# A change to a kernel

A Trainium2 kernel in raw Bass. Each change is traced through the code before it is run; then its result is given, and at the end why.

## The inputs

From the reference program:

~~~python
D_MODEL = 1024
BATCH = 1
SEQ = 512
DEPTH = 2
N_A = max(1, DEPTH // 2)
N_B = DEPTH - N_A
HGRN_HEADS = 8
HGRN_DK = D_MODEL // HGRN_HEADS
HGRN_DV = D_MODEL // HGRN_HEADS
HGRN_FDIM = HGRN_HEADS * HGRN_DK
HGRN_CHUNK = 16
SB_HEADS = 8
SB_HEAD_DIM = 128
SB_DIM = SB_HEADS * SB_HEAD_DIM
SB_QBLOCK = 128
PEER_HEADS = 4
PEER_NKEYS = 128
PEER_N = PEER_NKEYS * PEER_NKEYS
PEER_DK = 256
PEER_TOPK = 16
PEER_TOKEN_BLOCK = 128
NORM_EPS = 1e-6
DEPTH_2 = 1
CONV_CH = 512
CONV_WIDTH = 31
N_HEADS = 8
N_KV_HEADS = 2
HEAD_DIM = 64
WINDOW = 128
ATTN_BLOCK = 128
N_GROUPS = 4
EXPERTS_PER_GROUP = 8
N_EXPERTS = N_GROUPS * EXPERTS_PER_GROUP
EXPERT_TOP_K = 2
D_FF_EXPERT = 512
MOE_BLOCK = 128
Q_DIM = N_HEADS * HEAD_DIM
KV_DIM = N_KV_HEADS * HEAD_DIM
IN_COLS = 2 * CONV_CH + Q_DIM + 2 * KV_DIM + 2 * D_MODEL
_drawn_inputs = setup_inputs
def setup_inputs(seed=0):
    out = dict(first_inputs(seed))
    for name, value in second_inputs(seed + 1).items():
        if name != "x":
            out[name + "_2"] = value
    return out
def setup_inputs(seed=0):
    import zlib
    import numpy as np
    out = dict(_drawn_inputs(seed))
    spreads = {}
    factors = {'norm_mix_g': 3.157,
     'norm_ffn_g': 3.292,
     'hgrn_onorm_g': 2.845,
     'kv_ada_b': 3.149,
     'kv_norm_g': 3.787,
     'ln_conv_g_2': 2.969,
     'ln_conv_b_2': 3.198,
     'sinks_2': 3.951,
     'b_expert_2': 9.667,
     'b_group_2': 3.629}
    for name, (base, spread) in spreads.items():
        noise = np.random.default_rng([zlib.crc32(name.encode()), seed]).standard_normal(out[name].shape)
        drawn = base * np.exp(spread * noise) if base else spread * noise
        out[name] = __import__('jax').numpy.asarray(drawn.astype(out[name].dtype))
    for name, factor in factors.items():
        out[name] = (out[name] * factor).astype(out[name].dtype)
    return out
~~~

## The kernel

This version passes the check below. Parts that the changes do not touch are left out, as marked.

~~~python
import concourse.bass as bass
from concourse import mybir
from contextlib import ExitStack
F32 = mybir.dt.float32
I32 = mybir.dt.int32
U32 = mybir.dt.uint32
ALU = mybir.AluOpType
ACT = mybir.ActivationFunctionType
AXIS_X = mybir.AxisListType.X
P = 128
D = 1024
SEQ = 512
TT = SEQ // P
KD = D // P
# ... lines 15 to 24 left out
def build_program(nc, A, out):
    ctx = ExitStack()
    with ctx:
        sems = {}
        def sem(name):
            if name not in sems:
                sems[name] = ctx.enter_context(nc.semaphore(name))
            return sems[name]
        REG = TT * D
        layout, at = {}, 0
        for name, words in (("h", REG), ("w0", REG), ("w1", REG), ("moda", 6 * D), ("r0", REG), ("r1", REG),
# ... lines 36 to 38 left out
                            ("tiny", 384)):
# ... lines 40 to 44 left out
        def mem(name, off, *dims, parts=(0, P), dt=None):
            pat, step = [], 1
            for d in reversed(dims):
                if isinstance(d, tuple):
                    pat.append([d[0], d[1]])
                    step = d[0] * d[1]
                else:
                    pat.append([step, d])
                    step *= d
            ap = bass.AP(arena, parts[0] * WORDS + layout[name] + off, [[WORDS, parts[1]]] + pat[::-1])
            return ap if dt is None else ap.bitcast(dt)
# ... lines 56 to 120 left out
        def load_weight(eng, i):
            src, dst = stream[i], wslot(i)
            if i in (marks["attn_out0"], marks["attn_out1"]):
                dst = dst.rearrange("p k n -> p (k n)").rearrange("p (j n) -> p j n", n=D)
                for a in range(2):
                    eng.dma_start(dst[64 * a:64 * a + 64], src[a]).then_inc(w_ready(i), 16)
# ... lines 127 to 133 left out
            eng.dma_start(dst, src).then_inc(w_ready(i), 16)
# ... lines 135 to 146 left out
        def w_arrived(pe, i):
            same = [j for j in range(i % 2, i + 1, 2) if (j in BESIDE_GATHERS) == (i in BESIDE_GATHERS)]
            n = len(same) + sum(c in same for c in (marks["attn_out0"], marks["attn_out1"]))
            pe.wait_ge(w_ready(i), 16 * n)
        ENG = ("pe", "act", "dve", "pool")
        def enter(eng, n):
            if n:
                for e in ENG:
                    eng.wait_ge(sem(f"left_{e}"), n)
        def leave(eng, who):
            eng.drain().then_inc(sem(f"left_{who}"), 1)
        chained = {"dve": 0, "act": 0, "pool": 0}
        def linker(eng, who):
            def link(ins):
                chained[who] += 1
                ins.then_inc(sem(f"chain_{who}"), 1)
                eng.wait_ge(sem(f"chain_{who}"), chained[who])
            return link
# ... lines 165 to 171 left out
        MODC = lambda n, k=0, w=1: mem("tiny", dict(shkv=0, sckv=8, sh1=16, sc1=24, sh1_0=64, sc1_0=72)[n] + k, w)
        GAINC = lambda n, k=0, w=KD: mem("tiny", dict(sckv=32, sc1=40, sc1_0=80)[n] + k, w)
# ... lines 174 to 176 left out
        ONC = lambda h: mem("tiny", 96 + h, 1)
        def setup_sp(sp):
# ... lines 179 to 181 left out
            for j in range(FIRST_CHUNKS):
                mod_load(sp, j)
        def setup_pool(pool):
            link = linker(pool, "pool")
# ... lines 186 to 228 left out
        def setup_act(act):
# ... lines 230 to 241 left out
            act.activation(mem("tiny", 104, KD), mem("tiny", 48, KD), ACT.Silu).then_inc(sem("c_silu"), 1)
# ... lines 243 to 245 left out
        def setup_dve(dve):
            dve.wait_ge(sem("turned_columns"), 1)
            dve.tensor_copy(mem("tiny", 0, 104), bank(0, 0, 104)).then_inc(sem("columns"), 1)
            dve.wait_ge(sem("columns"), 1)
            dve.tensor_tensor(mem("cols", COL_L0, 8), mem("tiny", 56, 8), mem("tiny", 88, 8), ALU.subtract)\
               .then_inc(sem("lb"), 1)
            dve.wait_ge(sem("c_silu"), 1)
            dve.tensor_copy(mem("tiny", 128, KD, 32), mem("tiny", 104, (1, KD), (0, 32))).then_inc(sem("c_silu"), 1)
# ... lines 254 to 256 left out
        def setup_pe(pe):
# ... lines 258 to 260 left out
            pe.wait_ge(sem("c_silu"), 2)
# ... lines 262 to 293 left out
        def ring_filled(eng, n):
            eng.wait_ge(sem(f"ring{n % NR}"), 16 * PAIR * (n // NR + 1))
# ... lines 296 to 301 left out
        TURNED = lambda t, *dims: mem("tiny", 256 + (t % 2) * NSEL, *(dims or (NSEL,)))
        E1 = lambda t, o, *dims: mem("chunk_causal", (t % 2) * NSEL + o, *dims)
        ROWS_V = lambda t, c, n=1: mem("tiny", 128 + (t % 2) * NSEL + c, n, dt=U32)
# ... lines 305 to 329 left out
            link(last)
            yield
            for g in range(Q2):
                last = dve.max_index(I(g, 8), V(g, 8), SC_REST(g))
            link(last)
            yield
            C1 = lambda h: mem("t", h * 256, 256)
            link(dve.tensor_tensor(mem("t", 0, PH, PK, PK), small(O_V, (2 * PK, PH), (1, PK), (0, PK)),
                                   small(O_V + PK, (2 * PK, PH), (0, PK), (1, PK)), ALU.add))
            dve.tensor_copy(small(O_IF, Q2 * PK), small(O_I, Q2 * PK, dt=U32))
            B = lambda h, o: small(O_BEST + h * PK + o, 8)
            Fl = lambda h, o: small(O_FLAT + h * PK + o, 8, dt=U32)
            for h in range(PH):
                last = dve.max(B(h, 0), C1(h))
            link(last)
            yield
            for h in range(PH):
                dve.max_index(Fl(h, 0), B(h, 0), C1(h))
                last = dve.match_replace(C1(h), B(h, 0), C1(h), -3e38)
            link(last)
            yield
            for h in range(PH):
                last = dve.max(B(h, 8), C1(h))
            link(last)
            gate = par_small(O_GATE, t, PH, PK)
            dve.tensor_tensor(gate, small(O_BEST, PH, PK), small(O_BEST, (PK, PH), (0, PK)), ALU.subtract)\
               .then_inc(sem("best"), 1)
            for h in range(PH):
                last = dve.max_index(Fl(h, 8), B(h, 8), C1(h))
            link(last)
            yield
            dve.tensor_single_scalar(small(O_A, NSEL, dt=U32), small(O_FLAT, NSEL, dt=U32), 4, ALU.logical_shift_right)
            link(dve.tensor_single_scalar(small(O_B, NSEL, dt=U32), small(O_FLAT, NSEL, dt=U32), PK - 1, ALU.bitwise_and))
            dve.tensor_copy(small(O_AF, NSEL), small(O_A, NSEL, dt=U32))
            link(dve.tensor_copy(small(O_BF, NSEL), small(O_B, NSEL, dt=U32)))
            oh = (mem("t", 0, NSEL, PK), mem("t", 0, PH, PK, PK))
            for o_sel, o_out, which in ((O_AF, O_E1, 0), (O_BF, O_E2, 1)):
                link(dve.tensor_tensor(oh[0], small(o_sel, (1, NSEL), (0, PK)), mem("iota", 0, (0, NSEL), (1, PK)), ALU.is_equal))
                link(dve.tensor_tensor(oh[1], oh[1], small(O_IF + which * PK, (2 * PK, PH), (0, PK), (1, PK)), ALU.mult))
                link(dve.tensor_reduce(small(o_out, NSEL) if which else E1(t, 0, NSEL), oh[0], AXIS_X, ALU.add))
                if which == 0:
                    yield
            link(dve.scalar_tensor_tensor(E1(t, 0, NSEL), E1(t, 0, NSEL), float(NKEYS), small(O_E2, NSEL),
                                          ALU.mult, ALU.add))
            if l:
                link(dve.tensor_scalar(E1(t, 0, NSEL), E1(t, 0, NSEL), float(l * NKEYS * NKEYS), None, ALU.add))
            dve.tensor_copy(par_small(O_IDX, t, NSEL, dt=U32), E1(t, 0, NSEL)).then_inc(sem("experts"), 1)
            yield
        U_TAB, V_TAB = (A[n].rearrange("l n d -> (l n) d") for n in ("peer_u", "peer_v"))
        G2 = lambda t, n0=0, n=D: mod((MOD0, MOD1)[t // TT]["g2"], n0, n)
        ACC, XB0 = 4, 6
        TURN = lambda t: (ACC, XB0)[t % 2]
        def gather_pool(pool, v, t, s):
            if s == 0:
                pool.wait_ge(sem("rows_v" if v else "experts"), t + 1)
            if (v, t, s) == (0, 0, 0):
                pool.wait_ge(sem("a_pe"), a_pe(0, "sc3"))
            for p in range(GR // PAIR):
                n = PAIR_NO[v, t, s, p]
                ring_free(pool, n)
                for k in range(PAIR):
                    q = p * PAIR + k
                    at = ROWS_V(t, q * NS + s) if v else par_small(O_IDX + s * GR + q, t, 1, dt=U32)
                    pool.indirect_dma_start(RING(n, k), None, (U_TAB, V_TAB)[v], bass.IndirectOffsetOnAxis(ap=at, axis=0))\
                        .then_inc(sem(f"ring{n % NR}"), 16)
        def dots_dve(dve, t, s):
            if s == 0:
                dve.wait_ge(sem("x_copied"), t + 1)
            for p in range(GR // PAIR):
                n = PAIR_NO[0, t, s, p]
                ring_filled(dve, n)
                for k in range(PAIR):
                    row = RING(n, k)
                    last = dve.tensor_tensor_reduce(out=row, in0=row, in1=bank(XB0, 0, D), scale=1.0, scalar=0.0,
                                                    op0=ALU.mult, op1=ALU.add,
                                                    accum_out=par_small(O_HID + s * GR + p * PAIR + k, t, 1))
                last.then_inc(sem("u_used"), 1)
        U_ALL = lambda t: (t + 1) * NS * (GR // PAIR)
        V_ALL = lambda t: (t + 1) * NS
        def x_copy_dve(dve, t):
# ... lines 410 to 416 stand in the diff
                dve.wait_ge(sem("b_dve"), b_dve(t >= TT + 2, f"xn{t % 2}"))
            else:
                dve.wait_ge(sem("a_dve"), a_dve(t >= 2, f"xn{t % 2}"))
            dve.tensor_copy(bank(XB0, 0, D), mem("r0", t % TT * D, D)).then_inc(sem("x_copied"), 1)
        def gelu_act(act, t):
            act.wait_ge(sem("u_used"), U_ALL(t))
            act.activation(par_small(O_W, t, NSEL), par_small(O_HID, t, NSEL), ACT.Gelu).then_inc(sem("gelu"), 1)
        def gate_exp_act(act, t):
            gate = par_small(O_GATE, t, NSEL)
            act.wait_ge(sem("best"), t + 1)
            act.activation(gate, gate, ACT.Exp).then_inc(sem("gate_exp"), 1)
        def weights_dve(dve, t, link):
            gate = par_small(O_GATE, t, PH, PK)
            dve.wait_ge(sem("gate_exp"), t + 1)
            link(dve.tensor_reduce(small(O_SUM, PH), gate, AXIS_X, ALU.add))
            link(dve.reciprocal(small(O_SUM, PH), small(O_SUM, PH)))
            link(dve.tensor_tensor(gate, gate, small(O_SUM, (1, PH), (0, PK)), ALU.mult))
            dve.wait_ge(sem("gelu"), t + 1)
            dve.tensor_tensor(par_small(O_W, t, NSEL), par_small(O_W, t, NSEL), par_small(O_GATE, t, NSEL), ALU.mult)\
               .then_inc(sem("weights"), 1)
        def turned_pe(pe, t, b, src):
            for g in range(GR):
                for k in range(GR):
                    last = pe.matmul(bank(b, g * NS, NS, parts=(32 * k, 32)), lhsT=mem("ident", 32 * g, 32),
                                     rhs=src(k), start=True, stop=True)
            return last
        def turn_rows_pe(pe, t):
            pe.wait_ge(sem("experts"), t + 1)
            if t >= 2:
                pe.wait_ge(sem("acc_used"), t - t % 2)
            turned_pe(pe, t, ACC + t % 2, lambda k: E1(t, k, (GR, NS))).then_inc(sem("turn_rows"), 1)
        def turn_rows_dve(dve, t):
            dve.wait_ge(sem("turn_rows"), t + 1)
            dve.tensor_copy(ROWS_V(t, 0, NSEL), bank(ACC + t % 2, 0, NSEL)).then_inc(sem("rows_v"), 1)
        def turn_pe(pe, t):
            pe.wait_ge(sem("weights"), t + 1)
            if t % 2 == 0:
                pe.wait_ge(sem("rows_v"), t + 1)
            if t % 2:
                pe.wait_ge(sem("u_used"), U_ALL(t))
            turned_pe(pe, t, TURN(t), lambda k: par_small(O_W + k, t, (GR, NS))).then_inc(sem("turn_mm"), 1)
        def turn_dve(dve, t):
            dve.wait_ge(sem("turn_mm"), t + 1)
            dve.tensor_copy(TURNED(t), bank(TURN(t), 0, NSEL)).then_inc(sem("turned"), 1)
        def spread_dve(dve, t, q):
            dve.wait_ge(sem("turned"), t + 1)
            g = 4 * t + q
            if g >= 2:
                dve.wait_ge(sem("v_used"), 4 * (g - 1))
            dve.tensor_tensor(SPREAD(q, GR, GR, 32), mem("tiny", 256 + (t % 2) * NSEL + 4 * q, (NS, GR), (1, GR), (0, 32)),
                              mem("cols", 72, (0, GR), (0, GR), (1, 32)), ALU.mult).then_inc(sem("spread"), 1)
        def sum_pe(pe, t, s):
            if s == 0 and t:
                pe.wait_ge(sem("acc_used"), t)
            if s % 4 == 0:
                pe.wait_ge(sem("spread"), t * 4 + s // 4 + 1)
            pairs = [PAIR_NO[1, t, s, p] for p in range(GR // PAIR)]
            for n in pairs:
                ring_filled(pe, n)
            for half in range(2):
                for g in range(GR):
                    last = pe.matmul(bank(ACC + half, 0, 512, parts=(32 * g, 32)),
                                     lhsT=mem("t", D + (s // 4 % 2) * 512 + (g * GR + s % 4) * 32, 32),
                                     rhs=RING(pairs[g // PAIR], g % PAIR)[:, half * 512:(half + 1) * 512],
                                     start=s == 0, stop=s == NS - 1, skip_group_check=True)
            last.then_inc(sem("v_used"), 1)
        def finish_dve(dve, t, link):
            dve.wait_ge(sem("v_used"), V_ALL(t))
            if t == 0:
                dve.wait_ge(sem("row_g2"), 16)
            link(dve.tensor_tensor(bank(ACC, 0, D), bank(ACC, 0, D), G2(t), ALU.mult))
            dve.tensor_tensor(H(t % TT), H(t % TT), bank(ACC, 0, D), ALU.add).then_inc(sem("acc_used"), 1)
        four = lambda name: [f"{name}{i}" for i in range(4)]
        XN = lambda t: mem("r0", t * D, D)
        CHUNKS = ([("sh1_0", h) for h in range(2)] + [("sc1_0", h) for h in range(2)]
                  + [(n, h) for n in ("g1_0", "sh2_0", "sc2_0", "g2_0", "shkv", "sckv", "sh1", "sc1", "g1", "sh2", "sc2", "g2") for h in range(2)])
        NCHUNK = len(CHUNKS)
        ROW_NAMES = ["g1_0", "sh2_0", "sc2_0", "g2_0", "g1", "sh2", "sc2", "g2"]
        SIX = ["sh1", "sc1", "g1", "sh2", "sc2", "g2"]
# ... lines 496 to 502 stand in the diff
        def mod_source(j):
            n, h = CHUNKS[j]
            if n in ("shkv", "sckv"):
                return w_cols(kva, 1024 * ("shkv", "sckv").index(n) + 512 * h), None
            l, at = (0, SIX.index(n[:-2])) if n[-2:] == "_0" else (1, SIX.index(n))
            return w_cols(ada[l], 1024 * at + 512 * h), A["ada_b"][l:l + 1, 1024 * at + 512 * h:1024 * at + 512 * h + 512]
        FIRST_CHUNKS = 4
        MOD_W = lambda j: mem(("r5", "r6", "r3", "r2")[j] if j < FIRST_CHUNKS else ("r5", "r6")[j % 2], 0, KD, 512)
        MOD_ACC = lambda j: mem("r0", 2 * D + 512 * (j % 2), 512)
        MOD_ROW = lambda j: mem(("r0", "r1")[j // 2 % 2], 3 * D + 512 * (j % 2), 512, parts=(0, 1))
        MOD_GAIN = lambda j: mem("r1", D * (CHUNKS[j][0] == "sc2") + 512 * CHUNKS[j][1], 512, parts=(0, 1))
        C_COLS = lambda k: mem("tiny", 128 + 32 * k, 32)
        C_COL = lambda k: mem("tiny", 104 + k, 1)
        FIRST_OF_32 = mem("cols", 121, 1)
        def mod_load(eng, j):
            eng.dma_start(MOD_W(j), mod_source(j)[0]).then_inc(sem(f"mod_w{j % 2}" if j >= FIRST_CHUNKS else f"mod_first{j}"), 16)
        def mod_arrived(eng, j):
            if j >= FIRST_CHUNKS:
                eng.wait_ge(sem(f"mod_w{j % 2}"), 16 * ((j - FIRST_CHUNKS) // 2 + 1))
# ... lines 522 to 527 stand in the diff
                if i % 2 and n[-2:] == "_0" and i in ROW_NO:
                    for c in (i - 1, i):
                        mod_stored(pool, c)
                    pool.dma_start(mod(MOD0[n[:-2]]), mod_rows[ROW_NO[i] // 2:ROW_NO[i] // 2 + 1, :].broadcast_to([P, D]))\
                        .then_inc(sem("row_g2" if n == "g2_0" else "row_in"), 16)
                i = j - 4
# ... lines 534 to 545 stand in the diff
                .then_inc(sem(f"mod_stored{i % 4}"), 16)
        def mod_stored(eng, j):
            eng.wait_ge(sem(f"mod_stored{j % 4}"), 16 * sum(i <= j and i % 4 == j % 4 for i in ROW_NO))
        def mods_stored(eng):
# ... lines 550 to 555 stand in the diff
                dve.wait_ge(sem("mod_part"), sum(BY_PE[:j + 1]))
                dve.tensor_copy(MOD_ACC(j), bank(6 + j % 2)).then_inc(sem("mod_acc"), 1)
                return
            mod_arrived(dve, j)
            link(dve.tensor_scalar(MOD_ACC(j), MOD_W(j)[:, 0, :], C_COL(0), None, ALU.mult))
            for k in range(1, KD):
                ins = dve.scalar_tensor_tensor(MOD_ACC(j), MOD_W(j)[:, k, :], C_COL(k), MOD_ACC(j), ALU.mult, ALU.add)
                if k < KD - 1:
                    link(ins)
            ins.then_inc(sem("mod_acc"), 1)
        def mod_parts_pe(pe, j):
            if not BY_PE[j]:
# ... lines 568 to 581 stand in the diff
            if j in ROW_NO:
                last = pe.matmul(bank(4 + j % 2, 0, 512, parts=(0, 1)), lhsT=over, rhs=MOD_ACC(j), start=True, stop=True)
            else:
                for m in range(4):
                    last = pe.matmul(bank(4 + j % 2, m, 1), lhsT=MOD_ACC(j)[:, m * P:(m + 1) * P], rhs=over, start=True, stop=True)
            last.then_inc(sem("mod_mm"), 1)
        def mod_out_dve(dve, j, link):
            n, h = CHUNKS[j]
            is_scale = n[:2] == "sc"
            dve.wait_ge(sem("mod_mm"), j + 1)
            if is_scale and j in ROW_NO:
                dve.wait_ge(sem("gains_in"), 16)
            if j in ROW_NO:
                dve.wait_ge(sem(f"mod_bias{j % 4}"), 16 * sum(i <= j and i % 4 == j % 4 for i in ROW_NO))
                ins = dve.scalar_tensor_tensor(MOD_ROW(j), bank(4 + j % 2, 0, 512, parts=(0, 1)), float(is_scale), MOD_ROW(j),
                                               ALU.add, ALU.add)
                if is_scale:
                    link(ins)
                    ins = dve.tensor_tensor(MOD_ROW(j), MOD_ROW(j), MOD_GAIN(j), ALU.mult)
                ins.then_inc(sem("mod_row"), 1)
                dve.wait_ge(sem("mod_row"), rows_before(j) + 1)
                dve.sem_inc(sem("mod_out"), 1)
                return
            to = MODC(n, 4 * h, 4)
            ins = dve.scalar_tensor_tensor(to, bank(4 + j % 2, 0, 4), float(is_scale), to, ALU.add, ALU.add)
            if is_scale:
                link(ins)
                ins = dve.tensor_tensor(to, to, GAINC(n, 4 * h, 4), ALU.mult)
            ins.then_inc(sem("mod_out"), 1)
        A_REGION = {("X", 0): ("r2", 0), ("F", 0): ("r2", 2 * D), ("C", 0): ("r3", 0), ("Q", 0): ("r3", 2 * D),
                    ("KN", 0): ("r4", 0), ("V", 0): ("r4", 2 * D), ("X", 1): ("r5", 0), ("F", 1): ("r5", 2 * D),
                    ("C", 1): ("r6", 0), ("Q", 1): ("r6", 2 * D), ("KN", 1): ("r0", 2 * D), ("V", 1): ("r1", 2 * D)}
        def ab(name, hf, o, *dims):
            r, off = A_REGION[name, hf]
            return mem(r, off + o, *dims)
        LEVELS = 4
        HCH = 2 * P // CHUNK
        MASK = lambda lv, *dims: mem("not_first", lv * P, *dims, dt=I32)
        RESETS = mem("c_rep", 256, 512)
        DECAY_AT = (0, HEADS * HCH, HEADS * HCH * 3 // 2, HEADS * HCH * 7 // 4)
        LASTS = lambda i: mem("c_rep", 768 + 32 * i, 32)
        STATE = lambda h, n=1: mem("t", 2 * D + h * P, n * P)
        ENDS = lambda hf, i: ab("C", hf, i * 512 + CHUNK - 1, (CHUNK, 32))
        def decay(lv, i, odd, n, w):
            per = HCH >> lv
            return mem("c_rep", DECAY_AT[lv] + i * (per // 2) + odd, (per, HEADS), (2, n), (0, w))
        def scan_names(pattern, hf):
            return [f"{n}{i}{a}" for i in range(2) for n, final in pattern for a in range(2) if final or (hf, i) != (1, 1)]
        scan_pe_names = lambda i: [f"{n}{i}{a}" for n in ("k2t", "om", "dl") for a in range(2)]
        scan_act_names = lambda i: [f"{n}{i}{a}" for n in ("k2e", "oe") for a in range(2)] + [f"osq{i}"]
        norm_names = lambda i: [f"{n}{i}{a}" for n in ("lo", "rs") for a in range(2)]
        LEAD_PE = (scan_pe_names(0) + ["ss00", "ss01"] + scan_pe_names(1) + ["o0", "ss10", "ss11", "o2", "o1",
                   "turn_2_0", "turn_2_1", "o3", "pq0", "pq1", "sc0", "sc1", "turn_2_2", "turn_2_3", "pq2", "pq3", "sc2", "sc3"])
        LEAD_ACT = (scan_act_names(0) + norm_names(0) + scan_act_names(1) + norm_names(1)
                    + ["sq2_0", "rms2_0", "x2_0", "x2_1", "sq2_1", "rms2_1", "qr0", "qr1", "sc0", "sc1",
                       "x2_2", "x2_3", "qr2", "qr3", "sc2", "sc3"])
        LEAD_DVE = ["st00", "st01", "gated0", "st10", "st11", "gated1", "h0", "xn0", "h1", "xn1"]
        A_PE = [["kt0", "kt1"] * (hf == 0) + four("turn") + four("f") + four("q") + four("v") + four("g") + [f"s{lv}{j}" for lv in range(LEVELS) for j in range(4)]
                + (LEAD_PE if hf == 0 else scan_names((("k2t", 0), ("om", 1), ("dl", 0)), hf) + four("ss") + four("o")
                   + four("turn_2_") + four("pq") + ["kt0", "kt1"] + four("sc")) for hf in range(2)]
        A_ACT = [["skt0", "skt1"] * (hf == 0) + ["sq0", "rms0", "sq1", "rms1"] + [f"x{k}" for k in range(KD)] + four("f") + four("q") + four("ln")
                 + [f"{n}{i}" for i in range(4) for n in ("e", "el")] + four("kn") + four("er") + four("g")
                 + (LEAD_ACT if hf == 0 else scan_names((("k2e", 0), ("oe", 1)), hf) + ["osq0", "osq1"] + four("lo") + four("rs")
                    + ["sq2_0", "rms2_0", "sq2_1", "rms2_1"] + [f"x2_{k}" for k in range(KD)] + four("qr") + four("skt") + four("sc"))
                 for hf in range(2)]
        A_DVE = [["raw0", "raw1"] + [f"fg{h}" for h in range(HEADS)] + four("cum") + ["qd0", "qd1", "v0", "qd2", "qd3", "v1"]
                 + [f"{n}{i}" for i in range(4) for n in ("re", "kk")] + ["v2"] + four("kr") + ["v3", "zero"]
                 + [f"lev{lv}{i}" for lv in range(LEVELS) for i in range(2)]
                 + (LEAD_DVE if hf == 0 else scan_names((("st", 0),), hf) + ["gated", "h0", "h1", "xn0", "xn1"]) for hf in range(2)]
        by_half = lambda names: lambda hf, name: int(hf) * len(names[0]) + names[int(hf)].index(name) + 1
        a_pe, a_act, a_dve = by_half(A_PE), by_half(A_ACT), by_half(A_DVE)
        A_LAST_USE = [["f1", "f3", "q1", "q3", "v1", "v3", "g1", "g3"] + tail
                      for tail in (["o1", "o3", "pq3"], ["o1", "o3", "pq1", "pq3", "kt1"])]
        def turned_both_pe(pe, src, did):
            for b in range(4):
                for k in (2 * b, 2 * b + 1):
                    for i in range(2):
                        last = pe.transpose(bank(b, (k % 2) * 256 + i * P, P), src(i, k), ident)
                did(last)
        def project_pe(pe, first, i, rhs, did):
# ... lines 662 to 672 left out
        def first_pe(pe, hf):
            on_act = lambda name: pe.wait_ge(sem("a_act"), a_act(hf, name))
            on_dve = lambda name: pe.wait_ge(sem("a_dve"), a_dve(hf, name))
            did = lambda ins: ins.then_inc(sem("a_pe"), 1)
# ... lines 677 to 872 left out
        def first_act(act, hf):
# ... lines 874 to 876 left out
            did = lambda ins: ins.then_inc(sem("a_act"), 1)
            pair = lambda n, i: ab(n, hf, i * 512, 512)
            act.wait_ge(sem(f"x_in{hf}"), 16)
            if hf:
                act.wait_ge(sem("mod_out"), NCHUNK)
# ... lines 882 to 999 left out
        def first_dve(dve, hf, link):
# ... lines 1001 to 1003 left out
            did = lambda ins: ins.then_inc(sem("a_dve"), 1)
# ... lines 1005 to 1211 left out
        def tail_dve(dve, hf, on_pe, on_act, did, link, rows):
            for i in range(4):
# ... lines 1214 to 1216 left out
                add = dve.tensor_tensor(H(t, 512 * (i // 2), 512), H(t, 512 * (i // 2), 512), bank(i), ALU.add)
# ... lines 1218 to 1253 left out
        def block_pe(pe, hf):
            on_act = lambda name: pe.wait_ge(sem("b_act"), b_act(hf, name))
            on_dve = lambda name: pe.wait_ge(sem("b_dve"), b_dve(hf, name))
            did = lambda ins: ins.then_inc(sem("b_pe"), 1)
# ... lines 1258 to 1310 left out
        def block_act(act, hf):
# ... lines 1312 to 1314 left out
            did = lambda ins: ins.then_inc(sem("b_act"), 1)
            act.wait_ge(sem("acc_used"), 2 * hf + 2)
            act.wait_ge(sem("mod_out"), NCHUNK)
# ... lines 1318 to 1371 left out
        def block_dve(dve, hf, link):
            on_pe = lambda name: dve.wait_ge(sem("b_pe"), b_pe(hf, name))
            on_act = lambda name: dve.wait_ge(sem("b_act"), b_act(hf, name))
            did = lambda ins: ins.then_inc(sem("b_dve"), 1)
            dve.wait_ge(sem("mod_out"), NCHUNK)
# ... lines 1377 to 1393 left out
        CW, CC = 31, 4
# ... lines 1395 to 1398 left out
        CV = lambda c, o, n: mem("r6", c * PADW + o, n)
# ... lines 1400 to 1402 left out
        CCOL = lambda c, r, n=1: mem("r6", C_SMALL + c * CROWS + r, n)
# ... lines 1404 to 1447 left out
        def window_pool(pool):
            link = linker(pool, "pool")
# ... lines 1450 to 1457 left out
        def second_pe(pe, hf):
            on_act = lambda name: pe.wait_ge(sem("c_act"), c_act(hf, name))
            on_dve = lambda name: pe.wait_ge(sem("c_dve"), c_dve(hf, name))
            did = lambda ins: ins.then_inc(sem("c_pe"), 1)
# ... lines 1462 to 1616 left out
        def second_act(act, hf):
# ... lines 1618 to 1620 left out
            did = lambda ins: ins.then_inc(sem("c_act"), 1)
# ... lines 1622 to 1722 left out
        def second_dve(dve, hf, link):
# ... lines 1724 to 1726 left out
            did = lambda ins: ins.then_inc(sem("c_dve"), 1)
            rstd = lambda t: link(dve.reciprocal(mem("cols", COL_RSTD + t, 1), mem("cols", COL_RMS + t, 1)))
            def taps(seg):
                done = sum(n for s, n in TAP_SEGS[hf].items() if s < seg)
                for q in range(done, done + TAP_SEGS[hf].get(seg, 0)):
                    i, c = TAPS[q]
                    if i == 0:
                        on_self("cv1")
                        ins = dve.tensor_scalar(Y2(hf, c), CV(c, 256 * hf, 256), CCOL(c, 0), CCOL(c, CW), ALU.mult, ALU.add)
                    else:
                        dve.wait_ge(sem("tap"), hf * len(TAPS) + q - CC + 1)
                        ins = dve.scalar_tensor_tensor(Y2(hf, c), CV(c, 256 * hf + i, 256), CCOL(c, i), Y2(hf, c), ALU.mult, ALU.add)
                    ins.then_inc(sem("tap"), 1)
# ... lines 1740 to 1835 left out
            for g in range(4):
                t = 2 * hf + g % 2
                on_pe(f"o{g}")
                add = dve.tensor_tensor(H(t, 512 * (g // 2), 512), H(t, 512 * (g // 2), 512), bank(g), ALU.add)
# ... lines 1840 to 1854 left out
        def second_loads(act):
# ... lines 1856 to 1858 left out
            got = lambda ins: ins.then_inc(sem("c_const"), 16)
# ... lines 1860 to 1880 left out
        def segs_at(w, s):
            if w in (1, 2):
                return sum((seg_step, seg_step_2)[w - 1](i) == s for i in range(SEGS))
            if w == 0:
                return sum(first_step(i) == s for i in range(A_SEGS))
            return sum(seg2_step(i) == s for i in range(SEGS2))
# ... lines 1887 to 1954 left out
        def rows_dve(dve):
            link = linker(dve, "dve")
# ... lines 1957 to 1963 left out
            beside = list(BESIDE_ROUTE.values()) + [(NCHUNK - 1, 0), (NCHUNK - 1, 1)]
# ... lines 1965 to 1974 left out
            mod_acc_dve(dve, NCHUNK - 1, link)
            routes = {}
            for w in range(TILES // 2):
# ... lines 1978 to 1984 left out
                for s in range(STEPS):
# ... lines 1986 to 1988 left out
                    if not v:
                        if step == 0:
                            x_copy_dve(dve, (a, b)[tile])
                            if w == 0 and tile == 0:
                                mod_out_dve(dve, NCHUNK - 1, link)
# ... lines 1994 to 2018 left out
        def rows_pool(pool):
            mods_pool(pool)
            for w in range(TILES // 2):
                if w == 2:
                    window_pool(pool)
                for n, (v, tile, s) in enumerate(ORDERS[w]):
# ... lines 2025 to 2029 left out
                    if (w, n) == (0, 1):
                        mod_store(pool, NCHUNK - 1)
# ... lines 2032 to 2046 left out
        def zero_slots(pool):
            link = linker(pool, "pool")
# ... lines 2049 to 2075 left out
        def route2_dve(dve):
            link = linker(dve, "dve")
# ... lines 2078 to 2210 left out
        def n_blocks(eng):
            return eng.value_load(m2(M_TOT, 1, dt=I32)[0:1], min_val=NE, max_val=MAXB)
# ... lines 2213 to 2217 left out
        def experts_dve(dve):
# ... lines 2219 to 2227 left out
            link = linker(dve, "dve")
# ... lines 2229 to 2271 left out
        def combine_dve(dve):
            link = linker(dve, "dve")
# ... lines 2274 to 2290 left out
        nothing = lambda eng: None
# ... lines 2292 to 2355 left out
~~~

## The check

Each version is built for the chip and then run in the instruction-level simulator with its race detector on. The run must end, and the outputs must be finite and agree with the reference within bounds. A version can fail by a data race, a semaphore race, a deadlock, NaN or inf, wrong values, a read of memory that it has not written, or a refusal by the build. The simulator fills memory that was never written with NaN and refuses most reads of bytes that still belong to an earlier tile.

## Change 1, to the kernel above

~~~diff
--- before.py
+++ after.py
@@ -410,7 +410,7 @@
             if t:
                 dve.wait_ge(sem("u_used"), U_ALL(t - 1))
             else:
-                dve.wait_ge(sem("mod_acc"), NCHUNK)
+                mod_accumulated(dve, NCHUNK - 1)
             if t and t % 2 == 0:
                 dve.wait_ge(sem("turned"), t)
             if t >= TT:
@@ -496,7 +496,8 @@
         ROW_NO = {j: ROW_NAMES.index(n) * 2 + h for j, (n, h) in enumerate(CHUNKS) if n in ROW_NAMES}
         rows_before = lambda j: sum(i < j for i in ROW_NO)
         MOD_SEG = {1 + int((j - 4) * 1.25): j for j in range(4, 17)} | dict(zip((17, 18, 19, 20, 21, 24, 28, 30, 31, 32, 33), range(17, NCHUNK)))
-        BY_PE = [j < 4 or 17 <= j < 22 or j >= 26 for j in range(NCHUNK)]
+        BY_PE = [j < 4 or j in (18, 20) or j >= 26 for j in range(NCHUNK)]
+        BY_POOL = [5 <= j <= 25 and j % 2 == 1 for j in range(NCHUNK)]
         GAINS_USED = 26
         BESIDE_ROUTE = {2: (25, 1), 3: (26, 0), 7: (26, 1)}
         mod_rows = nc.dram_tensor("mod_rows", [len(ROW_NAMES), D], F32, kind="Internal").ap()
@@ -522,6 +523,8 @@
             else:
                 eng.wait_ge(sem(f"mod_first{j}"), 16)
         def mods_pool(pool):
+            link = linker(pool, "pool")
+            pool.wait_ge(sem("c_silu"), 2)
             for j in range(FIRST_CHUNKS, NCHUNK + 6):
                 i = j - 6
                 n = CHUNKS[i][0] if 0 <= i < NCHUNK else ""
@@ -534,12 +537,28 @@
                 if i in ROW_NO and i < NCHUNK - 1:
                     mod_store(pool, i)
                 if j < NCHUNK:
-                    pool.wait_ge(sem("mod_acc"), j - 1 if j >= FIRST_CHUNKS + 2 else j - FIRST_CHUNKS + 1)
+                    mod_accumulated(pool, j - 2 if j >= FIRST_CHUNKS + 2 else j - FIRST_CHUNKS)
                     mod_load(pool, j)
                     if j in ROW_NO:
                         if j - 4 in ROW_NO:
                             mod_stored(pool, j - 4)
                         pool.dma_start(MOD_ROW(j), mod_source(j)[1]).then_inc(sem(f"mod_bias{j % 4}"), 16)
+                if j - 1 < NCHUNK and BY_POOL[j - 1]:
+                    mod_acc_pool(pool, j - 1, link)
+        def mod_acc_pool(pool, j, link):
+            pool.wait_ge(sem("mod_mm"), j - 1)
+            mod_arrived(pool, j)
+            link(pool.tensor_scalar(MOD_ACC(j), MOD_W(j)[:, 0, :], C_COL(0), None, ALU.mult))
+            for k in range(1, KD):
+                ins = pool.scalar_tensor_tensor(MOD_ACC(j), MOD_W(j)[:, k, :], C_COL(k), MOD_ACC(j), ALU.mult, ALU.add)
+                if k < KD - 1:
+                    link(ins)
+            ins.then_inc(sem("mod_acc_pool"), 1)
+        def mod_accumulated(eng, j):
+            if BY_POOL[j]:
+                eng.wait_ge(sem("mod_acc_pool"), sum(BY_POOL[:j + 1]))
+            else:
+                eng.wait_ge(sem("mod_acc"), j + 1 - sum(BY_POOL[:j + 1]))
         def mod_store(pool, i):
             pool.wait_ge(sem("mod_row"), rows_before(i) + 1)
             pool.dma_start(mod_rows[ROW_NO[i] // 2:ROW_NO[i] // 2 + 1, 512 * (i % 2):512 * (i % 2) + 512], MOD_ROW(i))\
@@ -550,6 +569,8 @@
             for j in sorted(ROW_NO)[-4:]:
                 mod_stored(eng, j)
         def mod_acc_dve(dve, j, link):
+            if BY_POOL[j]:
+                return
             if j >= 2:
                 dve.wait_ge(sem("mod_mm"), j - 1)
             if BY_PE[j]:
@@ -568,14 +589,14 @@
                 return
             mod_arrived(pe, j)
             if j >= 2:
-                pe.wait_ge(sem("mod_acc"), j - 1)
+                mod_accumulated(pe, max(i for i in range(j) if BY_PE[i] and i % 2 == j % 2))
             for k0 in (0, 4):
                 for q in range(4):
                     last = pe.matmul(bank(6 + j % 2, 0, 512, parts=(32 * q, 32)), lhsT=C_COLS(k0 + q), rhs=MOD_W(j)[:, k0 + q, :],
                                      start=k0 == 0, stop=k0 == 4, skip_group_check=True)
             last.then_inc(sem("mod_part"), 1)
         def mod_sum_pe(pe, j):
-            pe.wait_ge(sem("mod_acc"), j + 1)
+            mod_accumulated(pe, j)
             if j >= 2:
                 pe.wait_ge(sem("mod_out"), j - 1)
             over = FIRST_OF_32 if BY_PE[j] else mem("ones", 0, 1)
~~~

### Trace

1. The hunks in order.
 - `x_copy_dve`: the t = 0 wait becomes `mod_accumulated(dve, NCHUNK - 1)`. It guards banks 6 and 7 (`XB0`).
 - `BY_PE` loses 17, 19 and 21. `BY_POOL` is new, with 5, 7, ..., 25.
 - `mods_pool`: gains a `link`, a wait on `c_silu` >= 2, a new wait before each load, and a call of `mod_acc_pool` for chunk j - 1.
 - `mod_acc_pool`: writes `MOD_ACC(j)` (r0), reads `MOD_W(j)` (r6) and `C_COL` (tiny 104..111), increments `mod_acc_pool`.
 - `mod_accumulated`: picks the semaphore and count for a chunk.
 - `mod_acc_dve`: returns at once for a Pool chunk.
 - `mod_parts_pe` and `mod_sum_pe`: changed waits around banks 6/7 and `MOD_ACC`.

2. Counts. `CHUNKS` has 4 + 24 entries, so `NCHUNK` = 28. `BY_PE` is 0..3, 18, 20, 26, 27, which is 8 chunks. `BY_POOL` has 11. DVE arithmetic keeps 4, 6, ..., 16, 22, 24, which is 9. The sets are disjoint and 8 + 9 + 11 = 28. DVE increments `mod_acc` 8 + 9 = 17 times. `mod_accumulated(·, 27)` asks for 28 - 11 = 17, so it is reachable. For chunk 4 it asks 5 - 0 = 5, the fifth DVE increment. For chunk 6 it asks 7 - 1 = 6: chunks 0..4 and 6. For chunk 24 it asks 25 - 10 = 15: 0..4 is 5, then 6..24 even is 10. For chunk 25 it asks `mod_acc_pool` >= 11. Each count names exactly its chunk, given that each engine takes its chunks in ascending order.

3. Is `mod_acc_pool` incremented by one engine only? Yes, once per chunk from the last `scalar_tensor_tensor`. The other seven instructions increment `chain_pool`. `chained` is shared per engine name, so a second `linker(pool, "pool")` continues the count. No increment is attached twice to one instruction: the last has k = 7 and skips `link`. Closed.

4. Are `MOD_W` slots overwritten too early? `MOD_W(j)` for j >= 4 alternates r5, r6. At j = 4 and 5 the wait is for chunk 0 and 1, whose slots are r5 and r6, with counts 1 and 2 as before. At j = 6 it waits for chunk 4 (`mod_acc` >= 5). At j = 7 it waits for chunk 5 (`mod_acc_pool` >= 1), whose work Pool queued in iteration 6. At j = 18 it waits for chunk 16 on DVE. At j = 20 the wait is for chunk 18, and DVE's copy of 18 follows `mod_part`, so PE has finished reading r5. At j = 27 it waits for chunk 25 (`mod_acc_pool` >= 11), queued in iteration 26. Every wait covers the last reader of the same parity.

5. Is the data present when Pool reads it? `mod_arrived(pool, 5)` waits for `mod_w1` >= 16 * ((5-4)//2+1) = 16, and for 25 it waits for 16 * 11. Odd loads 5..25 are 11. The next odd load is issued only after the present chunk's accumulation, so two loads never fill one of these counts together. The full multiple of 16 is what the Trainium skill requires in its DMA page for landed data. Closed.

6. Is `C_COL` written and ordered for Pool? ACT's Silu increments `c_silu` to 1. DVE waits for 1, copies the columns, then increments to 2. Pool waits for 2, so the Silu write is ordered. Tiny 104..111 is outside `ONC` (96..103), `MODC`/`GAINC` (below 96), and `C_COLS`/`ROWS_V`/`TURNED` (128 up), so no printed later writer touches it. The new wait adds no cycle: Pool's former first wait, `mod_acc` >= 1, already needed PE's products, and `setup_pe` waits for `c_silu` >= 2.

7. `MOD_ACC(j)` lies at r0 2D + 512 * (j % 2). Pool writes only the odd half, from j = 5 to 25. DVE writes the odd half at 1, 3 and 27.
 - At j = 5 Pool waits `mod_mm` >= 4, so PE has consumed chunk 3, and that read followed DVE's write.
 - At j = 15 it waits for 14, chunk 13 being consumed.
 - At j = 27 DVE waits `mod_mm` >= 26, so chunk 25's read, and with it Pool's write, is past.
 Within a chunk, each in-place step has a `link` between, so the reads of `MOD_ACC` see the completed previous step. That also meets the Trainium skill's GPSIMD warning that consecutive Pool instructions are no barrier. PE reads after `mod_accumulated(pe, j)`. Closed.

8. Banks 6 and 7. `mod_parts_pe` for 2 and 3 waits for chunks 0 and 1 (counts 1 and 2). For 18 it waits for chunk 2 (count 3), for 20 chunk 18 (19 - 7 = 12), for 26 chunk 20 (21 - 8 = 13), for 27 chunk 3 (count 4). These are the last DVE copies out of the same bank. The earlier wait at 27 was stronger, but Pool's and DVE's arithmetic chunks do not touch PSUM, so nothing in the chunk code needed it. Whether the left-out PE code uses bank 7 between and leaned on that wait cannot be seen. `MOD_W(27)` is still guarded by `mod_w1` >= 192, and odd loads 5..27 are 12. DVE's `mod_part` target is `sum(BY_PE[:j+1])`: 5 at 18, 6 at 20, 8 at 27, matching PE's emission.

9. `x_copy_dve` at t = 0 overwrites banks 6 and 7. The last reads of them are DVE's copies for 26 and 27, and 17 increments include both. `mod_acc_dve(dve, NCHUNK - 1, link)` is issued before the tile loop, so the wait is met. No Pool chunk has data in these banks.

10. Can PE, DVE and Pool wait in a ring? Take j = 5. In iteration 6 Pool waits for chunk 4 on DVE, loads 6, then waits `mod_mm` >= 4 and accumulates 5. PE's `mod_sum_pe(5)` then proceeds. Take chunk 13 in iteration 14: the store `i = 10` needs `mod_row` for chunk 10, the load needs DVE chunk 12, and the accumulation needs chunk 11 summed. All are lower than 13. For chunk 25 in iteration 26: store of 22, DVE chunk 24, `mod_mm` >= 24 (chunk 23). DVE waits on Pool only through `mod_mm`, whose value for chunk j needs Pool's accumulation of at most j. Iteration 27's wait for chunk 25 is on Pool's own earlier work. The load of chunk j - 1 precedes its accumulation by an iteration. Every edge goes to a lower chunk, or to an earlier instruction of the same chunk. With the calls in ascending order, no ring forms.

11. Bias rows: does the weaker pre-load wait expose `MOD_ROW(j)`? With j - 4 in `ROW_NO`, `mod_stored` still stands. For 20..23, where j - 4 is not in it, the slot's last users are 8..11, and the broadcast branch waited for their stores at iterations 15 and 17. For 4..7 there is no earlier row chunk. Closed for the printed users.

12. `mod_sum_pe` picks `FIRST_OF_32` by `BY_PE[j]`, otherwise ones. Chunks 17, 19 and 21 now hold all 128 per-partition sums in `MOD_ACC` and take ones, so the totals are right. Eight terms k = 0..7 are all included. Bank 4 + j % 2 is still guarded by `mod_out` >= j - 1.

13. Legality. The new Pool operands are fp32 in r0, r6 and tiny, all SBUF; none is PSUM. The Trainium skill does not say which arithmetic opcodes with a per-partition scalar Pool accepts, which leaves some build risk. The shapes `[P, 512]` agree on both sides. DVE's port sharing costs time, not correctness.

14. Other waits on `mod_acc` in left-out lines would now stall above 17. None is printed outside the converted ones, and later phases use `mod_out` >= `NCHUNK`, which is still raised for all 28 chunks. No printed line fails. The riskiest new access is Pool's write of `MOD_ACC(j)`, and `pool.wait_ge(sem("mod_mm"), j - 1)` closes it. The forecast is a pass, with residual risk in opcode support and unseen users of bank 7.

Verdict before the run: it passes the check (chance of passing: 82 in 100).

### Result

The version was refused by the build.

~~~text
ValueError: I-13795: Engine Pool is invalid for TensorScalarPtr instruction. Must be DVE. A scalar_tensor_tensor runs only on the Vector engine (DVE), and the compiler refuses the program. Use nc.vector.scalar_tensor_tensor
  line 2317, in <lambda>: lambda dve: (setup_dve(dve), rows_dve(dve)), lambda pool: (setup_pool(pool), rows_pool(pool)))
  line 2041, in rows_pool: mods_pool(pool)
  line 547, in mods_pool: mod_acc_pool(pool, j - 1, link)
  line 553, in mod_acc_pool: ins = pool.scalar_tensor_tensor(MOD_ACC(j), MOD_W(j)[:, k, :], C_COL(k), MOD_ACC(j), ALU.mult, ALU.add)
~~~

## Trying a fix

The message names `pool.scalar_tensor_tensor` in `mod_acc_pool`, reached through `mods_pool`: the build refuses that instruction on Pool because it runs only on DVE. Change 1 brought it in by copying DVE's arithmetic from `mod_acc_dve`. Its loop issues it for k = 1..7, for each of the 11 chunks in `BY_POOL`. Step 13 left this legality open as a risk. A repair has to form the same sum of eight products on Pool from plain instructions, without claiming scratch memory. `MOD_W(j)` can hold the products: only Pool reads it in a Pool chunk, and load j + 2 waits for `mod_acc_pool`. One broadcast `tensor_tensor` multiplies all eight rows, and three additions fold them 8 to 4 to 2 to 1. Moving the chunks back to DVE would undo the change.

~~~diff
--- before.py
+++ after.py
@@ -549,10 +549,9 @@
             pool.wait_ge(sem("mod_mm"), j - 1)
             mod_arrived(pool, j)
-            link(pool.tensor_scalar(MOD_ACC(j), MOD_W(j)[:, 0, :], C_COL(0), None, ALU.mult))
-            for k in range(1, KD):
-                ins = pool.scalar_tensor_tensor(MOD_ACC(j), MOD_W(j)[:, k, :], C_COL(k), MOD_ACC(j), ALU.mult, ALU.add)
-                if k < KD - 1:
-                    link(ins)
-            ins.then_inc(sem("mod_acc_pool"), 1)
+            link(pool.tensor_tensor(MOD_W(j), MOD_W(j), mem("tiny", 104, (1, KD), (0, 512)), ALU.mult))
+            for n in (KD // 2, KD // 4):
+                link(pool.tensor_tensor(MOD_W(j)[:, 0:n, :], MOD_W(j)[:, 0:n, :], MOD_W(j)[:, n:2 * n, :], ALU.add))
+            pool.tensor_tensor(MOD_ACC(j), MOD_W(j)[:, 0, :], MOD_W(j)[:, 1, :], ALU.add)\
+                .then_inc(sem("mod_acc_pool"), 1)
         def mod_accumulated(eng, j):
             if BY_POOL[j]:
~~~

Only `tensor_tensor` on fp32 SBUF operands remains in `mod_acc_pool`, so the refusal should go. Each step is linked before the next, `mod_acc_pool` still rises once per chunk, and its last increment follows every use of `MOD_W(j)`. The in-place products are a new write, ordered after `mod_arrived` and before load j + 2. The sum's order changes only rounding. The remaining risk is a left-out wait on `mod_acc` above 17, or left-out use of bank 7, hidden by the refusal. Chance of passing: 76 in 100.

The patched version passed the check.

The pass confirms that Pool's `tensor_tensor`, with a zero-step broadcast input and in-place output, builds and gives values within bounds; the patched version was not run on a chip. The patch cures the fault. It also replaces `pool.tensor_scalar`, which the message does not name, so the pass does not tell whether that call alone would have been accepted. All eleven Pool chunks stay on Pool, and no order is added. `MOD_W(j)` now loses its weights to products. The `mod_acc` and bank 7 risks named in the forecast did not show. The printed code has no other place to mend.

## Why change 1 failed

The rule that decides the case comes from the message: a `scalar_tensor_tensor` runs on the Vector engine alone, whatever memory its operands lie in. Before the change eight of the eleven chunks now in `BY_POOL` were accumulated on DVE in `mod_acc_dve`, and 17, 19 and 21 went through PE's matmuls, so this arithmetic issued no `scalar_tensor_tensor` on Pool. The builder stops at the first such call, so the failing version never had a semaphore or a memory order tested.

On a chip. The build refuses this version, so no program exists and nothing reaches a chip.

The trace in hindsight. Step 13 went wrong. It tested only memory, dtype and shape ("all SBUF; none is PSUM") and left the opcode as "some build risk", never settling it against the engine. The printed code gives a hint, not proof: every `scalar_tensor_tensor` printed before the change is a `dve.` call, and so is every `tensor_scalar` printed there.

Step 14's "No printed line fails" is false. It ranked Pool's write of `MOD_ACC(j)` as the riskiest access and put the opcode into residual risk, though a new opcode on a new engine is met at build, before any wait matters.

Step 10's "DVE waits on Pool only through `mod_mm`" is false: DVE also waits for DMAs that Pool issues, in `mod_arrived` and on `mod_bias`. Those loads are issued in the iteration of their own chunk, so its conclusion that no ring forms is not upset, and the patched version ran to its end. Step 11 holds: the stores of chunks 8 to 11 are waited for at iterations 15 and 17 through the broadcast branch, before the loads of 20 to 23. The counts in step 2 (8, 9 and 11 chunks, target 17) recount correctly.

To carry over. When a change moves arithmetic from the Vector engine to Pool, check each instruction kind against the engine as well as its operands' memory: the fused `scalar_tensor_tensor` is refused on Pool, while `tensor_tensor` on SBUF operands was accepted here.
